# A change to a kernel

A Trainium2 kernel in raw Bass. Each change is traced through the code before it is run; then its result is given, and at the end why.

## The inputs

From the reference program:

~~~python
D_MODEL = 1024
BATCH = 1
SEQ = 512
DEPTH = 2
DEC_BATCH = 8
DEC_SEQ = 8
PAST_LEN = 256
PAGE_SIZE = 128
D_MIX = D_MODEL
D_CONV = D_MIX // 4
N_HEADS = 8
HEAD_DIM = 64
N_KV = 2
GROUP = N_HEADS // N_KV
D_ATT = N_HEADS * HEAD_DIM
D_POOL = D_MIX - D_CONV - D_ATT
N_POOL = 4
POOL_GD = D_POOL // N_POOL
POOL_WINDOWS = (2, 4, 8, 16)
POOL_MAX = 16
CONV_W = 31
L_BLK = 64
TOP_N = 16
WINDOW = 512
Q_BLOCK = 128
DEC_Q_BLOCK = 1
FORCE = 1e4
NEG = -1e30
TINY = 1e-30
ATT_SCALE = HEAD_DIM ** -0.5
D_FF = 2816
N_EXPERTS = 8
TOP_K = 2
D_FF_E = 1408
ALPHA = (2 * DEPTH) ** 0.25
BETA = (8 * DEPTH) ** -0.25
LN_EPS = 1e-5
OFF_GLU = 2 * D_CONV
OFF_Q = OFF_GLU + D_ATT
OFF_KC = OFF_Q + 2 * N_KV * HEAD_DIM
OFF_KS = OFF_KC + 2 * N_KV * HEAD_DIM
OFF_KW = OFF_KS + 2 * N_KV * HEAD_DIM
OFF_GATE = OFF_KW + 3 * N_HEADS
D_IN = OFF_GATE + D_POOL
IN_SPLITS = (OFF_GLU, OFF_Q, OFF_KC, OFF_KS, OFF_KW, OFF_GATE)
kernel_name = 'hymba_conv_nsa_pool_deepnorm_step'
~~~

The reference program's inputs, by name, type and shape:

~~~text
x_prompt: float32 [1, 512, 1024]
x_sample: float32 [8, 8, 1024]
cache_cmp_kv: float32 [2, 20, 128, 2, 2, 64]
cache_slc_kv: float32 [2, 20, 128, 2, 2, 64]
cache_swa_kv: float32 [2, 8, 256, 2, 2, 64]
state_conv: float32 [2, 8, 30, 256]
state_pool: float32 [2, 8, 15, 256]
page_table: int32 [8, 2]
ln_in_g: float32 [1024]
ln_in_b: float32 [1024]
w_in: float32 [2, 1024, 2072]
b_in: float32 [2, 2072]
conv_dw_w: float32 [2, 31, 256]
conv_dw_b: float32 [2, 256]
conv_ln_g: float32 [2, 256]
conv_ln_b: float32 [2, 256]
conv_pw_w: float32 [2, 256, 256]
conv_pw_b: float32 [2, 256]
cmp_pe: float32 [2, 2, 64, 64]
cmp_w: float32 [2, 2, 4096, 64]
pool_w: float32 [2, 4, 64, 64]
pool_scale: float32 [2, 256]
w_out: float32 [2, 1024, 1024]
b_out: float32 [2, 1024]
ln1_g: float32 [2, 1024]
ln1_b: float32 [2, 1024]
ln2_g: float32 [2, 1024]
ln2_b: float32 [2, 1024]
ffn_w_gu: float32 [1, 1024, 5632]
ffn_w_dn: float32 [1, 2816, 1024]
moe_w_router: float32 [1, 1024, 8]
moe_b_router: float32 [1, 8]
moe_w_gu: float32 [1, 8, 1024, 2816]
moe_w_dn: float32 [1, 8, 1408, 1024]
~~~

## The kernel

This version passes the check below. Parts that the changes do not touch are left out, as marked.

~~~python
import concourse.bass as bass
import numpy as np
from concourse import mybir
from contextlib import ExitStack
F32 = mybir.dt.float32
F32R = mybir.dt.float32r
I32 = mybir.dt.int32
ALU = mybir.AluOpType
ACT = mybir.ActivationFunctionType
AX = mybir.AxisListType
P = 128
D = 1024
KD = D // P
SEQ, NB, TB = 512, 8, 8
NS = NB * TB
TOK = SEQ + NS
HALF = TOK // 2
DEPTH = 2
HD, NKV, GRP = 64, 2, 4
NH = NKV * GRP
PAST, PAGE = 256, 128
NPG = PAST // PAGE
LB = 64
NBP, NBS = SEQ // LB, PAST // LB
NBLK = NBP + NB * NBS
CW, PW = 31, 16
ALPHA = float((2 * DEPTH) ** 0.25)
EPS = 1e-5
FLOOR, TINY, BIG = -1e29, 1e-30, 3e32
DFF, DFE, NE = 2816, 1408, 8
NFC = DFF // 256
NEC = 6
# ... lines 33 to 36 left out
UP, US = CW - 1 + SEQ, CW - 1 + TB
# ... lines 38 to 44 stand in the diff
    for name, w in widths:
# ... lines 46 to 48 left out
PAR, NPAR = columns([("bin", 17), ("cw", 2 * CW), ("cb", 2), ("clg", 2), ("clb", 2), ("pwb", 2), ("psc", 2),
                     ("bo", KD), ("g1", KD), ("b1", KD), ("g2", KD), ("b2", KD)])
# ... lines 51 to 53 left out
def schedule():
# ... lines 55 to 63 stand in the diff
        out += [(f"lm1.{l}", "lnc"), (f"lv1.{l}", "act")]
# ... lines 65 to 76 left out
    def done(ins, event=own, start=0):
        ins.then_inc(event, 1)
        counts[id(event)] = counts[id(event)] + 1 if id(event) in counts else 1
        eng.wait_ge(event, start + counts[id(event)])
    return done
def program(nc, a):
    sched = schedule()
    ZI = {name: n for n, (name, _) in enumerate(sched)}
    ctx = ExitStack()
    with ctx:
        def sb(name, width, rows=P, dt=F32):
            return ctx.enter_context(nc.sbuf_tensor(name, [rows, width], dt))
        def in_place_of_next(name, width):
# ... lines 90 to 100 stand in the diff
        WR.append(sb("w1", 4096))
        WLO = in_place_of_next("w_low", 4096)
        WR.append(sb("w2", 4096))
        HLO = in_place_of_next("h_low", KD * TOK)
        QA = sb("qarena", 5 * D)
        KVZ = sb("kvz", 4 * TOK)
        GHI = in_place_of_next("hidden_high", 4096)
        CA = sb("carena", 4096)
# ... lines 109 to 111 left out
        PA = sb("parena", 5632)
        DLB = in_place_of_next("down_low", 4096)
        BIAS = sb("bias", NH * SEQ)
        PAR_ = sb("par", DEPTH * NPAR + 2 * KD)
        CON_ = sb("con", NCON)
        MEAN = sb("mean", P)
        MEANC = sb("meanc", P)
# ... lines 119 to 123 left out
        BQ = sb("bq", 4 * DEPTH)
        PT = sb("pages", NB * NPG, rows=1, dt=I32)
        SLOT = sb("slot", 10, dt=I32)
        TASK = sb("task", 2 * NT + 1, rows=1, dt=I32)
        PS = ctx.enter_context(nc.psum_tensor("ps", [P, 8, 512], F32))
# ... lines 129 to 138 left out
        wgate = X[:, 5 * TOK + 2 * EXT:5 * TOK + 2 * EXT + 192].rearrange("p (k n) -> p k n", k=KD)
# ... lines 140 to 142 left out
        qp = QA[:, 0:GRP * SEQ].rearrange("p (j n) -> p j n", j=GRP)
        qs = QA[:, NKV * GRP * SEQ:].rearrange("p (a b r) -> p a b r", a=NPAIR, b=2)
# ... lines 145 to 149 left out
        cmpt = PA[:, 0:2 * (NBLK + 1) * LB].rearrange("p (c b g l) -> p c b g l", c=2, g=NKV, l=LB // 2)
# ... lines 151 to 153 left out
        ptr = PA[:, 4096:5632].rearrange("p (s n) -> p s n", s=3)
# ... lines 155 to 160 stand in the diff
        piece_raw = [WR[1][:, D * i:D * (i + 1)] for i in range(4)]
        piece_parts = [(WHI[:, D * i:D * (i + 1)], WLO[:, D * i:D * (i + 1)]) for i in range(4)]
        silu = PA[:, 4 * TOK:5 * TOK]
        sq = PA[:, 5 * TOK:7 * TOK].rearrange("p (s n) -> p s n", s=2)
        hsum = PA[:, 8 * TOK:9 * TOK]
        std = PA[:, 7 * TOK:8 * TOK]
        poolw = CA[:, 2048:2048 + 2 * P].rearrange("p (c n) -> p c n", c=2)
        pww = CA[:, 2048 + 2 * P:2048 + 6 * P].rearrange("p (c n) -> p c n", c=2)
        cstd = CA[:, 2048 + 6 * P:2048 + 6 * P + TOK]
        csq = yt[:, 6:8, :]
        bias = BIAS[:, :].rearrange("p (h n) -> p h n", h=NH)
# ... lines 172 to 181 left out
        DOWN = [(0, 0), (1, 0), (2, 0), (0, 1), (1, 1), (3, 0)]
# ... lines 183 to 191 left out
        RT = KVZ[:, 640:1664]
# ... lines 193 to 201 left out
        def par(name, l, n=0, rows=P):
            at = l * NPAR + PAR[name] + n
            return PAR_[0:rows, at:at + 1]
        def z_pair(name):
            return 2 * (ZI[name] % 4)
        def pair(name, rows=P):
# ... lines 208 to 215 left out
        def pieces(name, rows=slice(0, P)):
            b = z_pair(name)
            return [(PS[rows, b, 0:HALF], 0, HALF), (PS[rows, b + 1, 0:SEQ - HALF], HALF, SEQ),
                    (PS[rows, b + 1, SEQ - HALF:HALF], SEQ, TOK)]
        def ev(name):
            return ctx.enter_context(nc.semaphore(name))
# ... lines 222 to 224 left out
        w_loaded = [ctx.enter_context(nc.semaphore(f"w_loaded{i}")) for i in range(3)]
# ... lines 226 to 231 stand in the diff
        z_full = ev("z_full")
        act_own, dve_own, pool_own = (ctx.enter_context(nc.semaphore(n)) for n in ("act_own", "dve_own", "pool_own"))
        consts_in = ctx.enter_context(nc.semaphore("consts_in"))
        x_in = [ctx.enter_context(nc.semaphore(f"x_in{i}")) for i in range(4)]
        states_in, pages_in, mixw_in = (ctx.enter_context(nc.semaphore(n)) for n in ("states_in", "pages_in", "mixw_in"))
        pair_in = [ctx.enter_context(nc.semaphore(f"pair_in{i}")) for i in range(2)]
        pt_in, out_kv, out_state, out_past = (ctx.enter_context(nc.semaphore(n)) for n in ("pt_in", "out_kv", "out_state", "out_past"))
        ones_set, qz_zeroed, zeros_set = ev("ones_set"), ev("qz_zeroed"), ev("zeros_set")
        ln_centered, ln_squared, ln_sq_used, ln_scaled, ln_out, ln_summed, h_high = (
            ev(n) for n in ("ln_centered", "ln_squared", "ln_sq_used", "ln_scaled", "ln_out", "ln_summed", "h_high_ready"))
# ... lines 242 to 245 left out
        h_scaled, gate_spread = ev("h_scaled"), ev("gate_spread")
# ... lines 247 to 249 left out
        x_turned, xT_ready, e_full, e_silu, e_hid, eT_full, eT_ready, e_down, e_yout = (
            ctx.enter_context(nc.semaphore(n)) for n in ("x_turned", "xT_ready", "e_full", "e_silu", "e_hid", "eT_full",
                                                         "eT_ready", "e_down", "e_yout"))
        ysb_free = ctx.enter_context(nc.semaphore("ysb_free"))
        x_high, up_high_ready, up_low_ready = (ctx.enter_context(nc.semaphore(n)) for n in ("x_high_ready", "up_high_ready", "up_low_ready"))
        dve_loop, act_loop = (ctx.enter_context(nc.semaphore(n)) for n in ("dve_loop", "act_loop"))
# ... lines 256 to 271 stand in the diff
                pieces_of["o", m, l] = len(piece_read)
# ... lines 273 to 283 left out
        ln_before = {}
        for i, (n, _) in enumerate(ln_order):
# ... lines 286 to 288 left out
        def ln_done(name):
            i, before = ln_before[name]
            return before + dict(ln_order)[name]
# ... lines 292 to 316 left out
        def _(sp):
            for i in range(4):
                sp.dma_start(x[:, 2 * i:2 * i + 2, :], a["xt"][:, 2 * i:2 * i + 2, :]).then_inc(x_in[i], 16)
# ... lines 320 to 334 stand in the diff
                if n >= 2:
                    sp.wait_ge(av_done, l * T_L + tiles_through(units.index(("sample", n - 2, None, 1))))
                elif n == 1:
                    sp.wait_ge(z_full, ZI[f"pw1.{l}"] + 1)
                for b in range(2):
                    for g in range(NPG):
                        sp.dma_start(cpair[:, n % 2, 0, b, g, :],
                                     a["slc_pages"][l, bass.ds(page[(2 * n + b) * NPG + g], 1), :, :].rearrange("a p n -> (a p) n")
                                     ).then_inc(pair_in[n % 2], 16)
                sp.dma_start(cpair[:, n % 2, 1], a["swa_pairs"][l, n]).then_inc(pair_in[n % 2], 16)
            def load_piece(l, p):
                if p >= 4:
# ... lines 347 to 358 stand in the diff
                                 a["state_pool"][l, :, c]).then_inc(states_in, 16)
# ... lines 360 to 362 left out
                for c in range(2):
                    sp.dma_start(ue[:, c, UP:].rearrange("p (b n) -> p b n", b=NB)[:, :, 0:CW - 1],
                                 a["state_conv"][l, :, c]).then_inc(states_in, 16)
                for b in range(NB):
                    for g in range(NPG):
                        at = NBP + b * NBS + g * (PAGE // LB)
                        sp.dma_start(cmpt[:, :, at:at + PAGE // LB],
# ... lines 370 to 389 stand in the diff
            sp.wait_ge(out_kv, 16 * 12)
            sp.wait_ge(av_done, T_L * DEPTH)
# ... lines 392 to 449 left out
        def _(pool):
# ... lines 451 to 453 left out
            done(nc.gpsimd.memset(ue[:, :, 0:CW - 1], 0.0))
# ... lines 455 to 461 stand in the diff
                    pool.wait_ge(z_free["dve"], freed(f"a{c}.{l}"))
                    pool.dma_start(a["out_conv_p"][l, c], ue[:, c, SEQ:UP]).then_inc(out_state, 16)
                    pool.dma_start(a["out_conv_s"][l, c],
                                   ue[:, c, UP:].rearrange("p (b n) -> p b n", b=NB)[:, :, TB:US]).then_inc(out_state, 16)
# ... lines 466 to 513 left out
        def _(act):
            done = in_order(act, act_own)
            def wait_z(name):
                act.wait_ge(z_full, ZI[name] + 1)
            def free_z(ins):
                done(ins, z_free["act"])
            def squares(lm, src, K, sq_):
                i, before = ln_before[lm]
                for k in range(K):
                    act.wait_ge(ln_centered, before + k + 1)
                    if k >= 2:
                        act.wait_ge(ln_sq_used, before - i + k - 1)
                    done(nc.scalar.activation(sq_[:, k % 2, :], src[:, k, :], ACT.Square), ln_squared)
            def deviation(lv, std_):
                wait_z(lv)
                free_z(nc.scalar.activation(flat(std_), pair(lv), ACT.Sqrt, bias=eps))
# ... lines 530 to 538 left out
            def shifted(lm, src, dst, b):
                for k in range(KD):
                    act.wait_ge(ln_scaled, ln_before[lm][1] + k + 1)
                    done(nc.scalar.activation(dst[:, k, :], src[:, k, :], ACT.Identity, bias=b(k)), ln_out)
# ... lines 543 to 559 stand in the diff
                        act.wait_ge(ln_out, ln_done("lm" if l == 0 else "lm2"))
                        if l == 1:
# ... lines 562 to 575 stand in the diff
                        for o in range(2):
                            done(nc.scalar.activation(cmpt[HD * o:HD * (o + 1), c, 0:NBP, g, :], rows[:, :, :, o], ACT.Copy), kc_spread)
                for c in range(2):
                    wait_z(f"p{c}.{l}")
                    for ps, lo, hi in pieces(f"p{c}.{l}"):
                        if hi <= SEQ:
                            done(nc.scalar.activation(ext[:, c, PW - 1 + lo:PW - 1 + hi], ps, ACT.Identity, bias=par("bin", l, 6 + c)))
                        else:
# ... lines 584 to 589 stand in the diff
                    src = gT[:, SEQ + 2 * TB * a_:SEQ + 2 * TB * (a_ + 1)].rearrange("p (b n) -> p b n", b=2)
                    ins = nc.scalar.activation(gx[:, a_ * P:(a_ + 1) * P].rearrange("p (b h n) -> p b h n", b=2, h=NH),
                                               src.unsqueeze(2).to_broadcast([24, 2, NH, TB]), ACT.Copy)
                    if a_ == NPAIR - 1:
# ... lines 594 to 605 stand in the diff
                    free_z(nc.scalar.activation(flat(yt[:, 6 + c, :]), pair(f"pm{c}.{l}"), ACT.Identity, scale=par("psc", l, c)))
# ... lines 607 to 661 left out
                for u in range(U_L + 3):
# ... lines 663 to 667 left out
                    for j in range(max(copies, heads)):
                        if j < copies:
# ... lines 670 to 678 stand in the diff
                for k in MIXED:
# ... lines 680 to 684 left out
                if l == 0:
# ... lines 686 to 693 left out
                    for c in range(NFC + 1):
                        for m in range(2 if c < NFC else 0):
# ... lines 696 to 699 left out
                            split_high(l, pieces_of[f"fg{m}", c] + 4)
# ... lines 701 to 707 stand in the diff
                r = P if t < 4 else NS
# ... lines 709 to 774 left out
        def _(dve):
            done = in_order(dve, dve_own)
            V = nc.vector
            def wait_z(name):
                dve.wait_ge(z_full, ZI[name] + 1)
# ... lines 780 to 790 left out
            def add_up(src, k):
                if k > 0:
                    first = src[:, 0, :] if k == 1 else hsum
                    ins = V.tensor_tensor(hsum, first, src[:, k, :], ALU.add)
                    if k == KD - 1:
# ... lines 796 to 803 stand in the diff
                    done(V.scalar_tensor_tensor(out=src[:, k, :], in0=src[:, k, :], scalar=g(k), in1=std,
                                                op0=ALU.mult, op1=ALU.mult), ln_scaled)
            def samples(ap):
                return ap.rearrange("p (b n) -> p b n", b=NB)
# ... lines 808 to 816 stand in the diff
                    dve.wait_ge(z_free["act"], freed(f"g{c}.{l}"))
                    wait_z(f"a{c}.{l}")
                    for ps, lo, hi in pieces(f"a{c}.{l}"):
                        if hi <= SEQ:
                            done(V.scalar_tensor_tensor(out=ue[:, c, CW - 1 + lo:CW - 1 + hi], in0=ps, scalar=par("bin", l, 2 + c),
                                                             in1=sig[:, c, lo:hi], op0=ALU.add, op1=ALU.mult))
                        else:
# ... lines 824 to 829 stand in the diff
                             (samples(conv[:, c, SEQ:TOK]), lambda k: samples(ue[:, c, UP:])[:, :, k:k + TB])]
                    for out_, src in views:
                        done(V.tensor_scalar(out_, src(0), par("cw", l, c * CW), par("cb", l, c), ALU.mult, ALU.add))
                    for k in range(1, CW):
                        for i, (out_, src) in enumerate(views):
# ... lines 835 to 840 stand in the diff
                dve.wait_ge(z_free["act"], freed(f"p1.{l}"))
# ... lines 842 to 856 left out
                first = pooled[:, :, 0:PW]
# ... lines 858 to 880 stand in the diff
                    ps = PS[0:HD, bk, 0:2 * (NBLK + 1)].rearrange("p (b g) -> p b g", g=NKV)
                    done(V.tensor_copy(SM[0:HD, 40:41], ps[:, NBLK, 0:1]))
                    if c == 0:
                        for g in range(NKV):
                            done(V.tensor_scalar(CBD[HD * g:HD * (g + 1), NBP * g:NBP * (g + 1)], ps[:, 0:NBP, g], SM[0:HD, 40:41], None, ALU.add))
# ... lines 886 to 896 stand in the diff
                gs = SM[:, 48:60].rearrange("p (a w) -> p a w", a=NPAIR)
# ... lines 898 to 992 left out
                def out(u):
# ... lines 994 to 1000 left out
                    else:
                        for g in range(NKV):
# ... lines 1003 to 1008 left out
                            else:
# ... lines 1010 to 1015 stand in the diff
# ... lines 1016 to 1020 left out
                    for j in range(GRP):
                        if j < to_max:
                            head_max(u, j)
                        if j < to_weigh:
# ... lines 1025 to 1030 stand in the diff
                dve.wait_ge(h_scaled, KD * (l + 1))
# ... lines 1032 to 1041 left out
                if l == 0:
# ... lines 1043 to 1047 left out
                    for c in range(NFC + 1):
# ... lines 1049 to 1060 left out
                        if c > 0:
                            for m in range(KD):
# ... lines 1063 to 1069 left out
                                if c == NFC:
# ... lines 1071 to 1077 stand in the diff
            each = lambda i: RT[:, 320 + 5 * i:325 + 5 * i]
# ... lines 1079 to 1213 left out
        def _(pe):
            M = nc.tensor.matmul
            def take(name):
                n = ZI[name]
                if n >= 4:
                    prev, owner = sched[n - 4]
                    pe.wait_ge(z_free[owner], freed(prev))
                return z_pair(name)
            def full(ins):
                ins.then_inc(z_full, 1)
            def halves():
                return [(0, slice(0, HALF)), (1, slice(HALF, TOK))]
            def product(name, steps, rows=P, normed=None):
                b = take(name)
                for i, (w, act_) in enumerate(steps):
                    if normed is not None:
                        pe.wait_ge(ln_out, normed + i + 1)
                    for n, cols in halves():
                        last = M(PS[0:rows, b + n, 0:HALF], w, act_[:, cols], start=(i == 0), stop=(i == len(steps) - 1))
                full(last)
            def means(lm, src, K, mean):
                product(lm, [(mean[:, :], src[:, k, :]) for k in range(K)])
            def variances(lm, lv, K, mean, sq_):
                before = ln_before[lm][1]
                b = take(lv)
                for k in range(K):
                    pe.wait_ge(ln_squared, before + k + 1)
                    for n, cols in halves():
                        last = M(PS[:, b + n, 0:HALF], mean[:, :], sq_[:, k % 2, cols], start=(k == 0), stop=(k == K - 1))
                    if k < K - 1:
                        last.then_inc(ln_sq_used, 1)
                full(last)
            def norm(lm, lv):
# ... lines 1247 to 1287 stand in the diff
                    b = take(f"vt{t}.{l}")
                    cols = slice(t * P, t * P + r)
# ... lines 1290 to 1295 stand in the diff
                for c in range(2):
                    product(f"pm{c}.{l}", [(poolw[:, c, :], pooled[:, c, :])])
                b = take(f"vct.{l}")
                pe.wait_ge(z_free["dve"], freed(f"cmp1.{l}"))
# ... lines 1300 to 1392 left out
                for u in range(U_L + 3):
# ... lines 1394 to 1412 left out
                    for e in range(scored, to_score):
# ... lines 1414 to 1428 stand in the diff
                    p = pieces_of["o", m, l]
# ... lines 1430 to 1561 left out
    bias = -slope[None, :, None] * dist[:, None, :]
    bias = np.where(dist[:, None, :] < 0, -1e30, bias)
# ... lines 1564 to 1600 left out
def layout(v):
    out = {}
    tok = np.concatenate([v["x_prompt"].reshape(SEQ, D), v["x_sample"].reshape(NS, D)])
    rows = lambda w: np.ascontiguousarray(w.reshape(-1, P, w.shape[-1]).transpose(1, 0, 2))
    out["xt"] = rows(np.ascontiguousarray(tok.T))
# ... lines 1606 to 1612 stand in the diff
    att = np.concatenate([256 + HD * hh + np.arange(HD) for j in range(GRP) for hh in (j, j + GRP)])
# ... lines 1614 to 1651 left out
    parts = []
# ... lines 1653 to 1678 left out
    rows = kv.reshape(DEPTH, 3, 2, NKV, HD, TOK).transpose(1, 0, 5, 2, 3, 4)
# ... lines 1680 to 1687 left out
~~~

## The check

Each version is built for the chip and then run in the instruction-level simulator with its race detector on. The run must end, and the outputs must be finite and agree with the reference within bounds. A version can fail by a data race, a semaphore race, a deadlock, NaN or inf, wrong values, a read of memory that it has not written, or a refusal by the build. The simulator fills memory that was never written with NaN and refuses most reads of bytes that still belong to an earlier tile.

## Change 1, to the kernel above

~~~diff
--- before.py
+++ after.py
@@ -38,7 +38,9 @@
 EP, ES = PW - 1 + SEQ, PW - 1 + TB
 EXT = EP + NB * ES
 NPAIR = NB // 2
+IN_ALL = 16
 SLOPE = [2.0 ** -(h + 1) for h in range(NH)]
+IN_TILES = ("g0", "g1", "a0", "a1", "ck", "cv", "sk", "sv", "wk", "wv", "p0", "p1", "q0", "q1", "q2", "q3")
 TILES = {"glu": ("g0", "g1", "a0", "a1"), "kcks": ("ck", "cv", "sk", "sv"), "kwp": ("wk", "wv", "p0", "p1"), "q": ("q0", "q1", "q2", "q3")}
 def columns(widths):
     at, out = 0, {}
@@ -55,9 +57,9 @@
     out = [("lm", "lnc"), ("lv", "act")]
     for l in range(DEPTH):
         out += [(f"{n}.{l}", "dve" if n[0] == "a" else "act") for key in ("glu", "kcks", "kwp") for n in TILES[key]]
-        out += [(f"gate.{l}", "act"), (f"cmp0.{l}", "dve"), (f"q0.{l}", "dve"), (f"q1.{l}", "dve"), (f"cm.{l}", "lnc")]
-        out += [(f"q2.{l}", "dve"), (f"q3.{l}", "dve"), (f"cvar.{l}", "act")]
-        out += [(f"vt{t}.{l}", "act") for t in range(5)]
+        out += [(f"gate.{l}", "act"), (f"cmp0.{l}", "dve"), (f"q0.{l}", "act"), (f"q1.{l}", "act"), (f"cm.{l}", "lnc")]
+        out += [(f"q2.{l}", "act"), (f"q3.{l}", "act")]
+        out += [(f"vt{t}.{l}", "act") for t in range(5)] + [(f"cvar.{l}", "act")]
         out += [(f"cmp1.{l}", "dve"), (f"pm0.{l}", "act"), (f"pm1.{l}", "act"), (f"vct.{l}", "act"), (f"gs.{l}", "dve")]
         out += [(f"pw{c}.{l}", "act") for c in range(2)]
         out += [(f"o{m}.{l}", "dve") for m in range(KD)]
@@ -90,11 +92,13 @@
             with nc.sbuf_tensor(name, [P, width], F32R) as t:
                 return t
         DHI = in_place_of_next("down_high", 4096)
+        INHI = in_place_of_next("in_high", KD * TOK)
         H = sb("h", KD * TOK)
         MHI = in_place_of_next("mixed_high", KD * TOK)
         X = sb("x", KD * TOK)
         HHI = in_place_of_next("h_high", KD * TOK)
         YT = sb("yt", KD * TOK)
+        INLO = in_place_of_next("in_low", KD * TOK)
         WHI = in_place_of_next("w_high", 4096)
         WR = [sb("w0", 4096)]
         WMID = in_place_of_next("w_middle", 4096)
@@ -155,6 +159,13 @@
         MIXED = (0, 1, 6, 7, 2, 3, 4, 5)
         tiles = lambda t: t[:, :].rearrange("p (k n) -> p k n", k=KD)
         h_parts = tiles(HHI), tiles(HLO)
+        in_parts = tiles(INHI), tiles(INLO)
+        in_at = [(WR[1], WMID, 512 + D * i) for i in range(3)] + [(WR[2], WLO, 3 * D)]
+        in_raw = [raw[:, at:at + D] for raw, _, at in in_at]
+        in_w_low = [low[:, at:at + D] for _, low, at in in_at]
+        in_w_high = [WLO[:, D * i:D * (i + 1)] for i in range(3)]
+        gate_parts = [WMID[:, 3584 + 192 * i:3584 + 192 * (i + 1)].rearrange("p (k n) -> p k n", k=KD) for i in range(2)]
+        cmpw = QA[:, 2048:4096].rearrange("p (l e) -> p l e", e=HD)
         mixed_parts = tiles(MHI), tiles(GLO)
         hid_parts = tuple(t[:, 0:4 * TOK].rearrange("p (s k n) -> p s k n", s=2, k=2) for t in (GHI, GLO))
         hid = PA[:, 5 * TOK:6 * TOK]
@@ -226,6 +237,10 @@
         d_loaded = [ctx.enter_context(nc.semaphore(f"d_loaded{i}")) for i in range(4)]
         dn_high_ready, dn_low_ready, eT_high_ready = (ctx.enter_context(nc.semaphore(n)) for n in ("dn_high_ready", "dn_low_ready", "eT_high_ready"))
         kc_spread = ev("kc_spread")
+        in_loaded = [ctx.enter_context(nc.semaphore(f"in_loaded{i}")) for i in range(4)]
+        cmp_in, bias_in = (ctx.enter_context(nc.semaphore(n)) for n in ("cmp_in", "bias_in"))
+        in_high, in_low, in_h_low, gate_high, gate_low, h_whole = (
+            ev(n) for n in ("in_high_ready", "in_low_ready", "in_h_low_ready", "gate_high_ready", "gate_low_ready", "h_whole_ready"))
         piece_in = [ctx.enter_context(nc.semaphore(f"piece_in{i}")) for i in range(4)]
         mixed_high, mixed_low = ev("mixed_high_ready"), ev("mixed_low_ready")
         w_high, w_low, h_low, hid_low = (ev(n) for n in ("w_high_ready", "w_low_ready", "h_low_ready", "hid_low_ready"))
@@ -256,16 +271,8 @@
         y_gathered = [ctx.enter_context(nc.semaphore(f"y_gathered{i}")) for i in range(4)]
         gate_exp, combined, dev_ready, first_picked = (ev(n) for n in ("gate_exp", "combined", "dev_ready", "first_picked"))
         fin_ready, out_y = ev("fin_ready"), [ctx.enter_context(nc.semaphore(f"out_y{i}")) for i in range(2)]
-        chunk_of = {}
-        for l in range(DEPTH):
-            for n in ["glu", "kcks", "kwp", "cmp", "q"]:
-                chunk_of[n, l] = len(chunk_of)
-        NWC = len(chunk_of)
-        last_read = {("glu", "a1"), ("kwp", "p1"), ("kcks", "sv"), ("q", "q3"), ("cmp", "cmp1")}
-        chunk_read = {}
-        for l in range(DEPTH):
-            for n, z in last_read:
-                chunk_read[chunk_of[n, l]] = z_full, ZI[f"{z}.{l}"] + 1
+        NWC = 0
+        in_read = [f"{n}.{l}" for l in range(DEPTH) for n in IN_TILES]
         pieces_of, piece_read, pieces_end = {}, [], []
         for l in range(DEPTH):
             for m in range(KD):
@@ -320,15 +327,16 @@
             sp.dma_start(PAR_[:, :], a["par"]).then_inc(consts_in, 16)
             sp.dma_start(CON_[:, :], a["con"]).then_inc(consts_in, 16)
             sp.dma_start(PT[:, :], a["page_table"]).then_inc(pt_in, 16)
-            sp.dma_start(BIAS[:, :], a["bias"]).then_inc(consts_in, 16)
-            def load_w(key, src, n=4096):
-                c = chunk_of[key]
-                if c >= 3:
-                    done, count = chunk_read[c - 3]
-                    sp.wait_ge(done, count)
-                if key == ("glu", 1):
+            def load_in(l, i):
+                n = l * IN_ALL + i
+                if i >= 4:
+                    sp.wait_ge(z_full, ZI[in_read[n - 4]] + 1)
+                elif l == 1 and i == 0:
                     sp.wait_ge(z_full, ZI[f"fd{KD - 1}.{NFC - 1}"] + 1)
-                sp.dma_start(WR[c % 3][:, 0:n], src).then_inc(w_loaded[c % 3], 16)
+                sp.dma_start(in_raw[n % 4], a["w_in"][l, i]).then_inc(in_loaded[n % 4], 16)
+            for i in range(4):
+                load_in(0, i)
+            sp.dma_start(BIAS[:, :], a["bias"]).then_inc(bias_in, 16)
             sp.wait_ge(pt_in, 16)
             page = [sp.value_load(PT[0:1, n:n + 1], min_val=0, max_val=a["cmp_pages"].shape[1] - 1) for n in range(NB * NPG)]
             def load_pair(l, n):
@@ -347,12 +355,12 @@
                     sp.wait_ge(w_low, p - 3)
                 if p == pieces_start[l]:
                     sp.wait_ge(z_full, ZI[f"cmp1.{l}"] + 1)
+                    sp.wait_ge(h_whole, KD * (l + 1))
                 sp.dma_start(piece_raw[p % 4], a["split_w"][p]).then_inc(piece_in[p % 4], 16)
             for l in range(DEPTH):
-                load_w(("glu", l), a["w_in"][l, 0])
-                load_w(("kcks", l), a["w_in"][l, 2])
-                load_w(("kwp", l), a["w_in"][l, 1])
-                sp.wait_ge(ln_out, ln_done("lm" if l == 0 else "lm2"))
+                for i in range(4 if l == 1 else 0):
+                    load_in(l, i)
+                sp.wait_ge(in_h_low, KD * (l + 1))
                 sp.dma_start(wgate, a["w_gate"][l]).then_inc(states_in, 16)
                 for c in range(2):
                     sp.dma_start(ext[:, c, EP:].rearrange("p (b n) -> p b n", b=NB)[:, :, 0:PW - 1],
@@ -370,20 +378,21 @@
                                      a["cmp_pages"][l, bass.ds(page[b * NPG + g], 1)].rearrange("a p c n -> (a p) c n")
                                      ).then_inc(pages_in, 16)
                 sp.dma_start(cmpt[:, :, NBLK], a["pe"][l]).then_inc(pages_in, 16)
-                load_w(("cmp", l), a["cmp_w"][l])
-                if l == 1:
-                    sp.wait_ge(z_full, ZI[f"fd{KD - 1}.{NFC - 1}"] + 1)
+                sp.dma_start(QA[:, 2048:4096], a["cmp_w"][l, :, 0:2048]).then_inc(cmp_in, 16)
                 sp.dma_start(poolw, a["pool_w"][l]).then_inc(mixw_in, 16)
                 sp.dma_start(pww, a["pw_w"][l]).then_inc(mixw_in, 16)
-                load_w(("q", l), a["w_in"][l, 3])
+                for i in range(4, IN_ALL):
+                    load_in(l, i)
+                sp.wait_ge(z_full, ZI[f"cmp0.{l}"] + 1)
+                sp.dma_start(QA[:, 2048:4096], a["cmp_w"][l, :, 2048:4096]).then_inc(cmp_in, 16)
                 sp.wait_ge(kc_spread, 8 * (l + 1))
                 sp.wait_ge(out_kv, 16 * 6 * (l + 1))
                 load_pair(l, 0)
                 sp.dma_start(a["out_past"][l], a["swa_cache"][l, :, TB:PAST, :]).then_inc(out_past, 16)
+                load_pair(l, 1)
+                load_pair(l, 2)
                 for p in range(pieces_start[l], pieces_start[l] + 4):
                     load_piece(l, p)
-                load_pair(l, 1)
-                load_pair(l, 2)
                 load_pair(l, 3)
                 for p in range(pieces_start[l] + 4, pieces_end[l]):
                     load_piece(l, p)
@@ -455,7 +464,7 @@
             done(nc.gpsimd.memset(SM[:, :], 0.0))
             done(nc.gpsimd.memset(CBD[:, :], 0.0))
             done(nc.gpsimd.memset(QA[:, NKV * GRP * SEQ:], 0.0), qz_zeroed)
-            pool.wait_ge(consts_in, 48)
+            pool.wait_ge(consts_in, 32)
             for l in range(DEPTH):
                 pool.wait_ge(states_in, 16 * 5 * (l + 1))
                 for c in range(2):
@@ -543,17 +552,36 @@
             def norm(lm, lv, src, dst, b):
                 deviations(lm, lv, src)
                 shifted(lm, src, dst, b)
+            def split_in_high(l, i):
+                n = l * IN_ALL + i
+                act.wait_ge(in_loaded[n % 4], 16 * (n // 4 + 1))
+                if i >= 3:
+                    wait_z(in_read[n - 3])
+                done(nc.scalar.activation(in_w_high[n % 3], in_raw[n % 4], ACT.Copy), in_high)
+            def norm_in(lm, lv, l, b):
+                squares(lm, x, KD, sq)
+                split_in_high(l, 0)
+                split_in_high(l, 1)
+                deviation(lv, std)
+                shifted(lm, x, in_parts[0], b)
+                split_in_high(l, 2)
             eps = SM[:, 42:43]
             act.wait_ge(qz_zeroed, 1)
             done(nc.scalar.activation(eps, SM[:, 41:42], ACT.Copy, bias=EPS))
             eps_last = SM[:, 43:44]
             done(nc.scalar.activation(eps_last, SM[:, 41:42], ACT.Copy, bias=EPS / ALPHA ** 2))
-            act.wait_ge(consts_in, 48)
-            norm("lm", "lv", x, h, lambda k: PAR_[:, DEPTH * NPAR + KD + k:DEPTH * NPAR + KD + k + 1])
+            act.wait_ge(consts_in, 32)
+            for l in range(DEPTH):
+                at = l * NPAR + PAR["bin"] + 12
+                done(nc.scalar.activation(BQ[:, 4 * l:4 * l + 4], PAR_[:, at:at + 4], ACT.Copy, scale=HD ** -0.5))
+            norm_in("lm", "lv", 0, lambda k: PAR_[:, DEPTH * NPAR + KD + k:DEPTH * NPAR + KD + k + 1])
             for l in range(DEPTH):
                 for c in range(2):
                     wait_z(f"g{c}.{l}")
                     free_z(nc.scalar.activation(flat(sig[:, c, :]), pair(f"g{c}.{l}"), ACT.Sigmoid, bias=par("bin", l, c)))
+                    split_in_high(l, 3 + c)
+                split_in_high(l, 5)
+                split_in_high(l, 6)
                 for c, name in enumerate(("ck", "cv")):
                     wait_z(f"{name}.{l}")
                     if c == 0:
@@ -562,14 +590,19 @@
                             act.wait_ge(out_kv, 16 * 6)
                     free_z(nc.scalar.activation(flat(kc_rows[:, c, :]), pair(f"{name}.{l}"), ACT.Identity, bias=par("bin", l, 8 + c)))
                     act.dma_start(a["out_kv"][l, c], kc_rows[:, c, :]).then_inc(out_kv, 16)
+                    split_in_high(l, 7 + c)
+                act.wait_ge(states_in, 16 * 5 * (l + 1))
+                done(nc.scalar.activation(gate_parts[0], wgate, ACT.Copy), gate_high)
                 for n, name in enumerate(("sk", "sv")):
                     wait_z(f"{name}.{l}")
                     free_z(nc.scalar.activation(flat(kvz[:, 2 + n, :]), pair(f"{name}.{l}"), ACT.Identity, bias=par("bin", l, 10 + n)))
                     act.dma_start(a["out_kv"][l, 2 + n], kvz[:, 2 + n, :]).then_inc(out_kv, 16)
+                    split_in_high(l, 9 + n)
                 for n, name in enumerate(("wk", "wv")):
                     wait_z(f"{name}.{l}")
                     free_z(nc.scalar.activation(flat(kvz[:, n, :]), pair(f"{name}.{l}"), ACT.Identity, bias=par("bin", l, 4 + n)))
                     act.dma_start(a["out_kv"][l, 4 + n], kvz[:, n, :]).then_inc(out_kv, 16)
+                    split_in_high(l, 11 + n)
                 for c in range(2):
                     for g in range(NKV):
                         rows = kc_rows[HD * g:HD * (g + 1), c, 0:SEQ].rearrange("p (b l o) -> p b l o", b=NBP, o=2)
@@ -584,6 +617,7 @@
                             free_z(nc.scalar.activation(
                                 ext[:, c, EP:].rearrange("p (b n) -> p b n", b=NB)[:, :, PW - 1:],
                                 ps.rearrange("p (b n) -> p b n", b=NB), ACT.Identity, bias=par("bin", l, 6 + c)))
+                    split_in_high(l, 13 + c)
                 wait_z(f"gate.{l}")
                 free_z(nc.scalar.activation(flat(gT), pair(f"gate.{l}", 24), ACT.Sigmoid, bias=par("bin", l, 16, 24)))
                 for a_ in range(NPAIR):
@@ -594,12 +628,34 @@
                         done(ins, gate_spread)
                     else:
                         done(ins)
+                def queries(j):
+                    name = f"q{j}.{l}"
+                    act.wait_ge(qz_zeroed, l + 1)
+                    wait_z(name)
+                    b = BQ[:, 4 * l + j:4 * l + j + 1]
+                    for ps, lo, hi in pieces(name):
+                        if hi <= SEQ:
+                            done(nc.scalar.activation(qp[:, j, lo:hi], ps, ACT.Identity, bias=b, scale=HD ** -0.5))
+                        else:
+                            for g in range(NKV):
+                                rows = slice(HD * g, HD * g + HD)
+                                for b2 in range(2):
+                                    at = b2 * HD + g * 32 + j * TB
+                                    ins = nc.scalar.activation(qs[rows, :, b2, at:at + TB],
+                                                               ps[rows, :].rearrange("p (a b n) -> p a b n", a=NPAIR, b=2)[:, :, b2, :],
+                                                               ACT.Identity, bias=b[rows, :], scale=HD ** -0.5)
+                                    (free_z if g == 1 and b2 == 1 else done)(ins)
+                queries(0)
+                split_in_high(l, 15)
+                queries(1)
+                queries(2)
                 squares(f"cm.{l}", conv, 2, csq)
-                deviation(f"cvar.{l}", cstd)
+                queries(3)
                 for t in range(5):
                     r = P if t < 4 else NS
                     wait_z(f"vt{t}.{l}")
                     free_z(nc.scalar.activation(vg[0:r, t, :], PS[0:r, z_pair(f"vt{t}.{l}"), 0:280], ACT.Copy))
+                deviation(f"cvar.{l}", cstd)
                 affine(f"cm.{l}", conv, conv, 2, "clg", "clb", l, ACT.Silu)
                 for c in range(2):
                     wait_z(f"pm{c}.{l}")
@@ -670,9 +726,9 @@
                             copy_tile(u - 3, j)
                         if j < heads:
                             exp(u - 1, j)
-                    if 4 <= u < 4 + KD:
-                        m = u - 4
-                        done(nc.scalar.activation(h[:, m, :], h[:, m, :], ACT.Identity, bias=par("bo", l, m), scale=ALPHA), h_scaled)
+                    if 1 <= u < 1 + KD:
+                        m = u - 1
+                        done(nc.scalar.activation(h[:, m, :], in_parts[0][:, m, :].bitcast(F32), ACT.Identity, bias=par("bo", l, m), scale=ALPHA), h_scaled)
                     elif 16 <= u < 20:
                         split_high(l, pieces_start[l] + u - 16)
                 act.wait_ge(o_out, O_L * (l + 1))
@@ -701,7 +757,7 @@
                             split_high(l, pieces_of[f"fu{m}", c] + 4)
                         for k in range(2 if c > 0 else 0):
                             split_high(l, pieces_of[k, c - 1] + 4)
-                    norm("lm2", "lv2", x, h, lambda k: par("b2", 0, k))
+                    norm_in("lm2", "lv2", 1, lambda k: par("b2", 0, k))
             wait_z("rl")
             free_z(nc.scalar.activation(flat(logits), pair("rl", NE), ACT.Copy))
             for t in range(5):
@@ -796,8 +852,14 @@
                         done(ins, ln_summed)
                     else:
                         done(ins)
-            def norm(lm, lv, src, g):
+            def split_in_low(l, i):
+                n = l * IN_ALL + i
+                dve.wait_ge(in_high, n + 1)
+                done(V.tensor_tensor(in_w_low[n % 4], in_raw[n % 4], in_w_high[n % 3].bitcast(F32), ALU.subtract), in_low)
+            def norm(lm, lv, src, g, l=None):
                 center(lm, src, KD)
+                for i in range(2 if l is not None else 0):
+                    split_in_low(l, i)
                 dve.wait_ge(z_free["act"], freed(lv))
                 done(V.reciprocal(std, std))
                 for k in range(KD):
@@ -808,9 +870,17 @@
             for k in range(KD):
                 dve.wait_ge(x_in[k // 2], 16)
                 add_up(x, k)
-            dve.wait_ge(consts_in, 48)
-            norm("lm", "lv", x, lambda k: PAR_[:, DEPTH * NPAR + k:DEPTH * NPAR + k + 1])
+            dve.wait_ge(consts_in, 32)
+            norm("lm", "lv", x, lambda k: PAR_[:, DEPTH * NPAR + k:DEPTH * NPAR + k + 1], 0)
             for l in range(DEPTH):
+                for k in range(KD):
+                    at = DEPTH * NPAR + KD + k
+                    b = PAR_[:, at:at + 1] if l == 0 else par("b2", 0, k)
+                    dve.wait_ge(ln_out, ln_before["lm" if l == 0 else "lm2"][1] + k + 1)
+                    done(V.scalar_tensor_tensor(out=in_parts[1][:, k, :], in0=x[:, k, :], scalar=b,
+                                                in1=in_parts[0][:, k, :].bitcast(F32), op0=ALU.add, op1=ALU.subtract), in_h_low)
+                for i in range(2, 5):
+                    split_in_low(l, i)
                 if l == 1:
                     dve.wait_ge(out_state, 16 * 8)
                 for c in range(2):
@@ -824,6 +894,8 @@
                             free_z(V.scalar_tensor_tensor(out=samples(ue[:, c, UP:])[:, :, CW - 1:], in0=samples(ps),
                                                           scalar=par("bin", l, 2 + c), in1=samples(sig[:, c, lo:hi]),
                                                           op0=ALU.add, op1=ALU.mult))
+                    if c == 0:
+                        split_in_low(l, 5)
                 dve.wait_ge(states_in, 16 * 5 * (l + 1))
                 for c in range(2):
                     views = [(conv[:, c, 0:SEQ], lambda k: ue[:, c, k:k + SEQ]),
@@ -835,6 +907,12 @@
                             ins = V.scalar_tensor_tensor(out=out_, in0=src(k), scalar=par("cw", l, c * CW + k), in1=out_,
                                                          op0=ALU.mult, op1=ALU.add)
                             (done(ins, conv_done) if k == CW - 1 and i == 1 else done(ins))
+                        taps = c * (CW - 1) + k - 1
+                        if taps % 5 == 1 and taps // 5 < IN_ALL - 6:
+                            split_in_low(l, 6 + taps // 5)
+                        if taps == 23:
+                            dve.wait_ge(gate_high, l + 1)
+                            done(V.tensor_tensor(gate_parts[1], wgate, gate_parts[0].bitcast(F32), ALU.subtract), gate_low)
                 dve.wait_ge(ln_out, ln_done("lm" if l == 0 else "lm2"))
                 done(V.memset(ext[:, :, 0:PW - 1], 0.0))
                 dve.wait_ge(states_in, 16 * 5 * (l + 1))
@@ -858,23 +936,6 @@
                 invt = CON_[:, CON["invt"]:CON["invt"] + 2 * PW].rearrange("p (c n) -> p c n", c=2)
                 done(V.tensor_tensor(first, win_b[:, :, PW - 1:2 * PW - 1], invt, ALU.mult))
                 done(V.tensor_tensor(first, first, ext[:, :, PW - 1:2 * PW - 1], ALU.subtract), pooled_ready)
-                def queries(j):
-                    name = f"q{j}.{l}"
-                    dve.wait_ge(qz_zeroed, l + 1)
-                    wait_z(name)
-                    b = par("bin", l, 12 + j)
-                    for ps, lo, hi in pieces(name):
-                        if hi <= SEQ:
-                            done(V.tensor_scalar(qp[:, j, lo:hi], ps, b, HD ** -0.5, ALU.add, ALU.mult))
-                        else:
-                            for g in range(NKV):
-                                rows = slice(HD * g, HD * g + HD)
-                                for b2 in range(2):
-                                    at = b2 * HD + g * 32 + j * TB
-                                    ins = V.tensor_scalar(qs[rows, :, b2, at:at + TB],
-                                                          ps[rows, :].rearrange("p (a b n) -> p a b n", a=NPAIR, b=2)[:, :, b2, :],
-                                                          b[rows, :], HD ** -0.5, ALU.add, ALU.mult)
-                                    (free_z if g == 1 and b2 == 1 else done)(ins)
                 def blocks(c):
                     wait_z(f"cmp{c}.{l}")
                     bk = z_pair(f"cmp{c}.{l}")
@@ -886,11 +947,7 @@
                     done(V.tensor_scalar(cct[0:HD, c, :], ps[:, 0:NBLK, 0], SM[0:HD, 40:41], None, ALU.add))
                     free_z(V.tensor_scalar(cct[HD:P, c, :], ps[:, 0:NBLK, 1], SM[0:HD, 40:41], None, ALU.add))
                 blocks(0)
-                queries(0)
-                queries(1)
                 center(f"cm.{l}", conv, 2)
-                queries(2)
-                queries(3)
                 scale(f"cvar.{l}", conv, 2, cstd)
                 blocks(1)
                 wait_z(f"gs.{l}")
@@ -1010,6 +1067,7 @@
                                 done(ins)
                     group[0] += 1
                 dve.wait_ge(out_state, 16 * 8 * (l + 1))
+                dve.wait_ge(bias_in, 16)
                 for u in range(U_L + 4):
                     to_max = to_weigh = 0
                     if u < U_L:
@@ -1025,6 +1083,11 @@
                             weigh(u - 2, j)
                     if u >= 4 and u % 2 == 1:
                         out(u - 4)
+                    if 2 <= u < 2 + KD:
+                        m = u - 2
+                        dve.wait_ge(h_scaled, KD * l + m + 1)
+                        done(V.scalar_tensor_tensor(out=h[:, m, :], in0=in_parts[1][:, m, :].bitcast(F32), scalar=ALPHA, in1=h[:, m, :],
+                                                    op0=ALU.mult, op1=ALU.add), h_whole)
                     if 16 < u <= 20:
                         split_low(l, pieces_start[l] + u - 17)
                 assert entry[0] == (l + 1) * S_L
@@ -1071,7 +1134,7 @@
                                     add_up(x, m)
                             for k in range(2):
                                 split_low(l, pieces_of[k, c - 1] + 4)
-                    norm("lm2", "lv2", x, lambda k: par("g2", 0, k))
+                    norm("lm2", "lv2", x, lambda k: par("g2", 0, k), 1)
             dve.wait_ge(moe_in, 32)
             mc = lambda name: MC[:, MCON[name]:MCON[name] + NE]
             cols = lambda i: RT[:, 40 * i:40 * i + 40].rearrange("p (t e) -> p t e", e=NE)
@@ -1247,41 +1310,59 @@
                 pe.wait_ge(ln_summed, NORM[lm] + 1)
                 product(lm, [(MEAN[:, :], hsum)])
                 variances(lm, lv, KD, MEAN, sq)
-            def weights(key):
-                c = chunk_of[key]
-                pe.wait_ge(w_loaded[c % 3], 16 * (c // 3 + 1))
-                return WR[c % 3][:, :].rearrange("p (k n) -> p k n", k=KD)
+            def split_product(name, steps, split=None, rows=P):
+                b = take(name)
+                for i, ((w_hi, w_lo), (a_hi, a_lo)) in enumerate(steps):
+                    if split is not None:
+                        pe.wait_ge(split[0], split[1] + i + 1)
+                    for j, (w, act_) in enumerate(((w_hi, a_hi), (w_hi, a_lo), (w_lo, a_hi))):
+                        for n, cols in halves():
+                            last = M(PS[0:rows, b + n, 0:HALF], w, act_[:, cols], start=(i == j == 0), stop=(i == len(steps) - 1 and j == 2))
+                full(last)
             pe.wait_ge(ones_set, 1)
             norm("lm", "lv")
             for l in range(DEPTH):
-                def project(key, names, normed=None):
-                    w = weights((key, l))
+                def in_weights(i):
+                    n = l * IN_ALL + i
+                    pe.wait_ge(in_low, n + 1)
+                    return [w.rearrange("p (k n) -> p k n", k=KD) for w in (in_w_high[n % 3], in_w_low[n % 4])]
+                def project(*names):
                     for name in names:
-                        i = TILES[key].index(name)
-                        product(f"{name}.{l}", [(w[:, k, i * P:(i + 1) * P], h[:, k, :]) for k in range(KD)],
-                                normed=normed if i == 0 else None)
+                        w_hi, w_lo = in_weights(IN_TILES.index(name))
+                        split_product(f"{name}.{l}", [((w_hi[:, k, :], w_lo[:, k, :]), [part[:, k, :] for part in in_parts]) for k in range(KD)])
+                def project_first():
+                    first = [(f"{name}.{l}", take(f"{name}.{l}"), in_weights(i)) for i, name in enumerate(("g0", "g1"))]
+                    for k in range(KD):
+                        pe.wait_ge(ln_out, ln_before["lm" if l == 0 else "lm2"][1] + k + 1)
+                        for name, b, parts in first:
+                            for j, w in enumerate(parts):
+                                for n, cols in halves():
+                                    M(PS[:, b + n, 0:HALF], w[:, k, :], in_parts[0][:, k, cols], start=(k == j == 0), stop=False)
+                    for at, (name, b, parts) in enumerate(first):
+                        for k in range(KD):
+                            if at == 0:
+                                pe.wait_ge(in_h_low, KD * l + k + 1)
+                            for n, cols in halves():
+                                last = M(PS[:, b + n, 0:HALF], parts[0][:, k, :], in_parts[1][:, k, cols], start=False, stop=(k == KD - 1))
+                        full(last)
                 def compress(c):
-                    ch = chunk_of["cmp", l]
-                    pe.wait_ge(w_loaded[ch % 3], 16 * (ch // 3 + 1))
-                    w = WR[ch % 3][:, :].rearrange("p (c l e) -> p c l e", c=2, e=HD)
+                    pe.wait_ge(cmp_in, 16 * (2 * l + c + 1))
                     b = take(f"cmp{c}.{l}")
                     for i in range(LB // 2):
-                        last = M(PS[0:HD, b, 0:2 * (NBLK + 1)], w[:, c, i, :], cmpt[:, c, :, :, i].rearrange("p b g -> p (b g)"),
+                        last = M(PS[0:HD, b, 0:2 * (NBLK + 1)], cmpw[:, i, :], cmpt[:, c, :, :, i].rearrange("p b g -> p (b g)"),
                                  start=(i == 0), stop=(i == LB // 2 - 1))
                     full(last)
-                project("glu", TILES["glu"], normed=ln_before["lm" if l == 0 else "lm2"][1])
-                project("kcks", TILES["kcks"])
-                project("kwp", TILES["kwp"])
-                pe.wait_ge(states_in, 16 * 5 * (l + 1))
-                product(f"gate.{l}", [(wgate[:, k, :], h[:, k, :]) for k in range(KD)], rows=24)
+                project_first()
+                project("a0", "a1", *TILES["kcks"], *TILES["kwp"])
+                pe.wait_ge(gate_low, l + 1)
+                split_product(f"gate.{l}", [([part[:, k, :] for part in gate_parts], [part[:, k, :] for part in in_parts]) for k in range(KD)], rows=24)
                 pe.wait_ge(pages_in, 16 * (NB * NPG + 1) * (l + 1))
                 pe.wait_ge(kc_spread, 8 * (l + 1))
                 compress(0)
-                project("q", ("q0", "q1"))
+                project("q0", "q1")
                 pe.wait_ge(conv_done, 2 * (l + 1))
                 means(f"cm.{l}", conv, 2, MEANC)
-                project("q", ("q2", "q3"))
-                variances(f"cm.{l}", f"cvar.{l}", 2, MEANC, csq)
+                project("q2", "q3")
                 pe.wait_ge(z_free["act"], freed(f"gate.{l}"))
                 for t in range(5):
                     r = P if t < 4 else NS
@@ -1290,6 +1371,7 @@
                     nc.tensor.transpose(PS[0:r, b, 0:P], kvz[:, 3, cols], ident)
                     nc.tensor.transpose(PS[0:r, b, P:2 * P], kvz[:, 1, cols], ident)
                     full(nc.tensor.transpose(PS[0:r, b, 256:280], gT[:, cols], ident[0:24, 0:24]))
+                variances(f"cm.{l}", f"cvar.{l}", 2, MEANC, csq)
                 compress(1)
                 pe.wait_ge(mixw_in, 32 * (l + 1))
                 pe.wait_ge(pooled_ready, l + 1)
@@ -1414,15 +1496,6 @@
                         scores(u, e)
                 pe.wait_ge(s_read, S_L * (l + 1))
                 pe.wait_ge(o_out, O_L * (l + 1))
-                def split_product(name, steps, split=None):
-                    b = take(name)
-                    for i, ((w_hi, w_lo), (a_hi, a_lo)) in enumerate(steps):
-                        if split is not None:
-                            pe.wait_ge(split[0], split[1] + i + 1)
-                        for j, (w, act_) in enumerate(((w_hi, a_hi), (w_hi, a_lo), (w_lo, a_hi))):
-                            for n, cols in halves():
-                                last = M(PS[:, b + n, 0:HALF], w, act_[:, cols], start=(i == j == 0), stop=(i == len(steps) - 1 and j == 2))
-                    full(last)
                 def piece(p, at):
                     return tuple(w[:, at:at + P] for w in piece_parts[p % 4])
                 for m in range(KD):
@@ -1606,7 +1679,8 @@
     heads = [512 + HD * hh + np.arange(HD) for j in range(GRP) for hh in (j, j + GRP)]
     order = {"glu": np.r_[256:512, 0:256], "kwp": np.r_[1536:1792, 1816:2072], "kcks": np.r_[1024:1536], "q": np.concatenate(heads)}
     gate = np.r_[1792:1816]
-    out["w_in"] = np.stack([np.stack([rows(w[:, order[n]]).reshape(P, -1) for n in ("glu", "kwp", "kcks", "q")]) for w in v["w_in"]])
+    out["w_in"] = np.stack([np.stack([rows(w[:, order[n][P * i:P * (i + 1)]]).reshape(P, -1) for n in ("glu", "kcks", "kwp", "q") for i in range(4)])
+                            for w in v["w_in"]])
     out["w_gate"] = np.stack([rows(w[:, gate]) for w in v["w_in"]])
     cw = v["cmp_w"].reshape(DEPTH, 2, LB // 2, 2, HD, HD)
     out["cmp_w"] = np.ascontiguousarray(cw.transpose(0, 3, 4, 1, 2, 5)).reshape(DEPTH, P, 4096)
~~~

### Trace

1. The hunks, in order.
- Constants `IN_ALL = 16`, `IN_TILES`.
- `schedule()`: q tiles pass from "dve" to "act"; `cvar` moves behind `vt0..4`.
- New F32R aliases: `INHI` placed before `H`, `INLO` placed before `WHI`.
- Views `in_parts`, `in_raw`, `in_w_low`, `in_w_high`, `gate_parts`, `cmpw`.
- New semaphores `in_loaded[4]`, `cmp_in`, `bias_in`, `in_high`, `in_low`, `in_h_low`, `gate_high`, `gate_low`, `h_whole`; `chunk_of` removed, `NWC = 0`.
- SP: `load_in` replaces `load_w`; BIAS gets its own semaphore; `load_piece` waits `h_whole`; `cmp_w` comes in two halves into `QA[:, 2048:4096]`; pairs 1 and 2 move before the pieces.
- `consts_in` waits drop from 48 to 32 on three engines.
- ACT: `split_in_high`, `norm_in`, `BQ`, gate split, `queries`, `h` rebuilt from `in_parts[0]`.
- DVE: `split_in_low`, low part of the activations, `gate_low`, `h_whole`.
- PE: `split_product`, `project_first`, `compress` from `cmpw`, `variances` moved.
- Host: `w_in` as 16 tiles in glu, kcks, kwp, q order.

2. Aliases. `in_place_of_next` opens and closes a tensor, so it shares the address of the next `sb`. `INHI` lies on `H`, `INLO` on `WHI` and `WR[0]`, `WMID` on `WR[1]`, `WLO` on `WR[2]`. `INLO` is 8 × 576 = 4608 wide while `w0` is 4096. It therefore runs 512 elements into `WR[1]`. Does that collide with weights? `in_at` starts at `512 + D * i`, so slots cover 512..3584, and `gate_parts` cover 3584..3968. The overlap is avoided. `in_w_high` takes `WLO` 0..3072 and raw slot 3 takes 3072..4096: disjoint. No `sb` grows.

3. Raw ring. `load_in` for i ≥ 4 waits `z_full` of `in_read[n - 4]`. That product waited `in_low, n + 1`, which follows `in_high`, so all readers of the slot are done. For l = 1, i = 0..3, only i = 0 waits, on the last `fd` product; loads 1..3 are issued behind that wait. Counts: n = 0 waits 16, n = 17 waits `16 * 5` on slot 1, n = 31 waits 128 on slot 3. One DMA per semaphore is in flight.

4. High ring. `split_in_high` for i ≥ 3 waits for the product n − 3, which read slot `n % 3` after DVE's subtract. At l = 1, n = 16 reuses slot 1, last read by tile 13, long finished by way of the o and ffn `z_full` waits. DVE writes `in_w_low[n % 4]` in place over the raw tile after `in_high` n + 1. ACT increments run 0,1,2 | 3,4 | 5,6 | 7,8 | 9,10 | 11,12 | 13,14 | 15, in order. DVE runs 0,1 | 2..4 | 5 | then `6 + taps // 5` at taps 1, 6, …, 46, giving 6..15. Taps reach 59, so all ten fire.

5. Cycle search, early part. ACT `split 3` needs g0, which needs lows 0, 1 and `in_h_low`; DVE issues these first. `split 5` needs a0 (low 2), `split 6` needs a1 (low 3). DVE low 5 follows the a0 evacuation, which waits g0 freed; ACT frees it before `split 3`. `ck` takes the pair of g0, `sk` that of a0, `sv` that of a1, freed by DVE before the convolution. Loads 4.. sit behind the `states_in` DMAs on SP, which need `in_h_low`. No cycle appears.

6. Cycle search, later part. Low 10 is at taps 21 and `gate_high` at taps 23. ACT issues `gate_high` after split 8, which needs `cv`, hence low 5. Split 13 follows the p0 evacuation and needs `in_read[10]` = p0; load 13 needs `wv`. Split 14 needs p1. Low 15 at taps 46 needs ACT past `queries(0)`. q0 needs the gate product, `cmp0`, low 12, and `take` four back. The order is p0, p1, gate, cmp0, q0, q1, cm, q2, q3: q0 takes p0's pair and q1 p1's, both freed by ACT. `compress(0)` needs `cmp_in` 16, `kc_spread` (ACT, after split 12) and `pages_in`. Split 15 waits `in_read[12]` = q0 and load 15, which needs p1. Then `conv_done` follows, and `cm` completes. q2 takes the gate pair; q3 takes cmp0's pair, freed in DVE `blocks(0)`, which follows a wait on ACT freeing p1. `center` comes next, ACT `squares` of K = 2 have no `ln_sq_used` wait, and `cvar` follows `vt4` on PE, ACT and in the schedule alike. The chain ends.

7. `cmpw` against `qp`. `qp` is `QA[:, 0:2048]`, `qs` starts at 4096, so `cmpw` at 2048..4096 is separate. The second half waits `z_full` of `cmp0`, which also implies the first DMA landed, so `cmp_in` 16, 32, 48, 64 is unambiguous. Whether attention uses that QA range is in lines left out. The l = 1 load follows `in_h_low` 16, after attention.

8. The low activations. DVE reads `x` and `in_parts[0]` after `ln_out` k + 1. `wgate` and `ext` lie in X; SP now waits `in_h_low, KD * (l + 1)` before overwriting, which covers the last DVE read. ACT's writes to `kc_rows` follow `z_full` of `ck`, later than g0, which waited all eight `in_h_low`. DVE's memset of `ext` is on the reading engine, where `done` waits for each of those reads before the engine goes on. For l = 1, `INLO` overwrites `WHI` and piece slot 0 after lm2, which follows the last `fd`.

9. Rebuilding `h`. ACT rewrites `h[:, m]` in place at u = 1..8; last PE reader of `in_parts[0]` is q3, and ACT waited on it in `queries(3)`. DVE adds `ALPHA * low` after `h_scaled` `KD*l+m+1`: ALPHA·(hi + lo) + bo, as before. Piece slot 0 is `WR[1]` 0..1024, over the `INLO` tail; `sp.wait_ge(h_whole, KD * (l + 1))` closes this. `split_high` at u = 16 writes `WHI` after its piece loaded; the wait inside it is left out. Does `h_whole` block pairs? It arrives at DVE u = 9, and pairs 1, 2 precede it; pair 3 follows. `load_pair(l, 2)` waits on `av_done` of sample 0; the order of `units` is left out, but that wait does not depend on the pieces.

10. Constants. `consts_in` now gets two DMAs, 32 is the full count. BIAS is awaited by DVE before its attention loop; its readers are left out. `BQ` is written on ACT with `done` before use: scale·ps + scale·b equals the old (ps + b)·scale. `bin` columns are unchanged and host tile order matches `IN_TILES`.

11. Legality. F32R operands are written by ACT and DVE, never by DMA: `in_raw` is F32. ACT reads PSUM rows 64..128 with bias on the same rows. The gate product has 24 columns of F32R weights into partitions 0..24, N = 288; the Trainium skill, page "PSUM — Partial Sum Buffer", records float32r matmuls with partial M on trn2. `project_first` interleaves two groups in pairs `2*(2%4)` and `2*(3%4)`, banks 4, 5 and 6, 7, each started once at k = j = 0, so no bank's bits are cleared mid-group.

12. Removed waits. `chunk_read` and `w_loaded` waits go with `load_w`; `NWC = 0` matches, as no mixer load increments `w_loaded` now. The `fd` wait before `poolw` is covered by the one in `load_in(1, 0)`.

13. Weighing. No race, cycle or count mismatch follows from the printed lines. The riskiest new access is the first piece load over the tail of `INLO` in `WR[1]`, closed by `sp.wait_ge(h_whole, KD * (l + 1))`. The remaining risk lies in the attention code that is left out. The version is expected to pass.

Verdict before the run: it passes the check (chance of passing: 66 in 100).

### Result

The version passed the check. It also gave the right result on a Trainium2 chip.

## Why change 1 passed

A near version read memory that it had not written, or went out of bounds:

~~~text
RuntimeError: Attempt to read data for sbuf tensor h (id: 8) accessed memory that's potentially conflicting with
  - in_high (line 92, 
~~~

From that version to this one:

~~~diff
--- before.py
+++ after.py
@@ -729,5 +729,5 @@
                     if 1 <= u < 1 + KD:
                         m = u - 1
-                        done(nc.scalar.activation(h[:, m, :], h[:, m, :], ACT.Identity, bias=par("bo", l, m), scale=ALPHA), h_scaled)
+                        done(nc.scalar.activation(h[:, m, :], in_parts[0][:, m, :].bitcast(F32), ACT.Identity, bias=par("bo", l, m), scale=ALPHA), h_scaled)
                     elif 16 <= u < 20:
                         split_high(l, pieces_start[l] + u - 16)
~~~

The tightest place is the buffer that `H` and `INHI` share. `INHI = in_place_of_next("in_high", KD * TOK)` stands directly before `H = sb("h", KD * TOK)`, so both names cover the same 4608 elements per partition. After the change, `shifted(lm, x, in_parts[0], b)` writes the first norm's output under the name `in_high`; the passing kernel wrote it under `h`, by `norm("lm", "lv", x, h, ...)`, which protected its in-place read.

The near version kept `activation(h[:, m, :], h[:, m, :], ...)`. There `h` is read before anything writes it under that name, and the message says so: a read of `h` "potentially conflicting with in_high". The rule comes from the message and the check: bytes belong to the tensor that last wrote them. This version reads `in_parts[0][:, m, :].bitcast(F32)` and writes `h[:, m, :]`, so ownership passes at that write. DVE reads `h[:, m, :]` only after `dve.wait_ge(h_scaled, KD * l + m + 1)`.

Both operands name the same address, so the near version would likely compute the same values on a chip (not run). Another shared range, the last 512 elements of `INLO` in `WR[1]`, is guarded by `sp.wait_ge(h_whole, KD * (l + 1))`.

The trace in hindsight. Steps 2 and 9 decided it: the alias of `INHI` on `H`, and the rebuild of `h`. Step 9 called it a rewrite "in place" without asking under which name the bytes were last written, the point the near version failed on. Step 6 is false in "q2 takes the gate pair; q3 takes cmp0's pair": four places back in the schedule, `cm` takes the gate pair, q2 that of `cmp0` and q3 that of q0. Step 4 is false in "last read by tile 13": `in_w_high[1]` is `WLO[:, D:2 * D]`, also the low half of `piece_parts[1]`, which later products read; the guard is the wait on the last `fd` product in `load_in(1, 0)`, passed on through `in_loaded`. Step 8 is incomplete in "DVE's memset of `ext` is on the reading engine": ACT's `shifted` reads `x` too, and `dve.wait_ge(ln_out, ln_done(...))` closes that. Steps 7, 9 and 10 rested on left-out lines (QA 2048..4096 in attention, `split_high`, `units`, the BIAS readers), as did step 12's "`NWC = 0` matches". The pass settles these for the check, and the build accepted step 11's 24-column F32R gate product.

To carry over. When a producer is redirected to an alias of an existing buffer, list every read still made under the old name and check that a write under that name comes between the alias's last write and the read; otherwise let the read go through the alias, as in this version.
